# A change to a kernel

A Trainium2 kernel in Tile. Each change is traced through the code before it is run; then its result is given, and at the end why.

## The inputs

From the reference program:

~~~python
D_MODEL = 2048
BATCH = 1
SEQ = 256
DEPTH = 2
N_BRANCH = 4
BRANCH_W = D_MODEL // 4
RET_HEADS = 4
RET_DK = BRANCH_W // (2 * RET_HEADS)
RET_DV = BRANCH_W // RET_HEADS
RET_CHUNK = 128
ROPE_BASE = 10000.0
S5_GROUP = 16
S5_GROUPS = BRANCH_W // S5_GROUP
S5_STATE = 64
GLA_HEADS = 4
GLA_DK = BRANCH_W // (2 * GLA_HEADS)
GLA_DV = BRANCH_W // GLA_HEADS
GLA_RANK = 16
GLA_GATE_TEMP = 16.0
GLA_CHUNK = 16
POOL_WINDOWS = (2, 4, 8, 16)
POOL_GROUP = BRANCH_W // len(POOL_WINDOWS)
POOL_PAD = max(POOL_WINDOWS)
D_FF = 5504
CONV_W = 3
EPS = 1e-6
IN_SIZES = (
    RET_HEADS * RET_DK, RET_HEADS * RET_DK, RET_HEADS * RET_DV, BRANCH_W,
    BRANCH_W,
    GLA_HEADS * GLA_DK, GLA_HEADS * GLA_DK, GLA_HEADS * GLA_DV, BRANCH_W, GLA_RANK,
    BRANCH_W,
    N_BRANCH * D_MODEL,
)
N_IN = sum(IN_SIZES)
kernel_name = 'hybrid_gated_parallel_mixer'
~~~

The reference program's inputs, by name, type and shape:

~~~text
x: float32 [1, 256, 2048]
positions: int32 [1, 256]
norm_mix_g: float32 [2, 2048]
w_in: float32 [2, 2048, 12304]
s5_a_re: float32 [2, 32, 64]
s5_a_im: float32 [2, 32, 64]
s5_log_dt: float32 [2, 32]
s5_b_re: float32 [2, 32, 64, 16]
s5_b_im: float32 [2, 32, 64, 16]
s5_c_re: float32 [2, 32, 16, 64]
s5_c_im: float32 [2, 32, 16, 64]
s5_d: float32 [2, 512]
s5_w_glu: float32 [2, 512, 512]
gla_w_gate: float32 [2, 16, 256]
gla_b_gate: float32 [2, 256]
pool_w: float32 [2, 4, 128, 128]
pool_scale: float32 [2, 512]
w_branch: float32 [2, 4, 512, 2048]
w_out: float32 [2, 2048, 2048]
norm_ffn_g: float32 [2, 2048]
w_up: float32 [2, 2048, 11008]
conv_w: float32 [2, 3, 11008]
conv_b: float32 [2, 11008]
w_down: float32 [2, 5504, 2048]
final_g: float32 [2048]
~~~

## The kernel

This version passes the check below. Parts that the changes do not touch are left out, as marked.

~~~python
import math
from contextlib import ExitStack, contextmanager
from types import SimpleNamespace
import numpy as np
import concourse.bass as bass
from concourse import mybir
from concourse._compat import with_exitstack
F32 = mybir.dt.float32
F32R = mybir.dt.float32r
I32 = mybir.dt.int32
U8 = mybir.dt.uint8
AF = mybir.ActivationFunctionType
ALU = mybir.AluOpType
D = 2048
T = 256
DEPTH = 2
KD = D // 128
FF = 5504
KF = FF // 128
NIN = 12304
EPS = 1e-6
MAGIC = 12582912.0
CHUNK = 1024
C_RQ, C_RV, C_RG, C_SU, C_GQ, C_GV, C_GG, C_GR, C_PU, C_GATE = (
    0, 512, 1024, 1536, 2048, 2560, 3072, 3584, 3600, 4112)
VEC = {}
# ... lines 27 to 32 left out
NVEC = _n
CON = {}
# ... lines 35 to 39 left out
NCON = _n
NMSK = 512 + 7 * 256
NOSYNC = mybir.DependencyInfo(mybir.DependencyClass.NoSync, mybir.DependencyReason.DATA)
POOL_WIN = (2, 4, 8, 16)
C2PI = 6.283185307179586
PI_A = 6.28125
PI_B = float(np.float32(np.round((C2PI - PI_A) * 2.0 ** 21) / 2.0 ** 21))
PI_C = float(np.float32(C2PI - PI_A - PI_B))
# ... lines 48 to 51 left out
WLIM = 0.4999998
def constants():
    c = np.zeros((128, NCON), np.float32)
    def put(name, v):
        o, w = CON[name]
        c[:, o:o + w] = v
# ... lines 58 to 69 left out
    put("inv", np.tile(inv.astype(np.float32), 4)[:, None])
# ... lines 71 to 74 left out
    tt = np.arange(T, dtype=np.float64)[None, :]
    dec = []
# ... lines 77 to 84 left out
    for lv in range(7):
        L = 1 << lv
# ... lines 87 to 90 left out
def colmajor(v):
    v = np.asarray(v)
    n = v.shape[-1] // 128
    return np.ascontiguousarray(np.swapaxes(v.reshape(v.shape[:-1] + (n, 128)), -1, -2))
# ... lines 95 to 103 left out
    vec = np.zeros((DEPTH, 128, NVEC), np.float32)
    def put(name, v):
        o, w = VEC[name]
        vec[:, :, o:o + w] = v
# ... lines 108 to 121 left out
    sB = np.zeros((DEPTH, 128, 2, 4, 128), np.float32)
    sC = np.zeros((DEPTH, 128, 2, 16, 32), np.float32)
# ... lines 124 to 134 left out
def trunk(ctx: ExitStack, tc, d, outT, dbg=None):
    nc = tc.nc
    tc.cur_priority = 1000000
    PS = bass.MemoryType.PSUM
    MM = dict(skip_group_check=True)
    cpool = ctx.enter_context(tc.tile_pool(name="cpool", bufs=1))
    xpool = ctx.enter_context(tc.tile_pool(name="xpool", bufs=1))
    rawp = ctx.enter_context(tc.tile_pool(name="rawp", bufs=3))
    hip = ctx.enter_context(tc.tile_pool(name="hip", bufs=3))
    lop = ctx.enter_context(tc.tile_pool(name="lop", bufs=3))
    sm = ctx.enter_context(tc.tile_pool(name="sm", bufs=2))
    P = SimpleNamespace()
    @contextmanager
    def narrow(l):
        with ExitStack() as pools:
            for name in ("sp", "mp") if l == 0 else ("mp", "sp"):
                p = pools.enter_context(tc.tile_pool(name=f"{name}{l}", bufs=2, space=PS, reuse_waits="tile"))
                if name == "mp":
                    P.main = p
                else:
                    P.small = lambda tag="ps", sp=p: sp.tile([128, 512], F32, tag=tag, name=tag)
            yield
    @contextmanager
    def wide(l):
        with tc.tile_pool(name=f"mw{l}", bufs=4, space=PS, reuse_waits="tile") as P.main:
            P.small = lambda: P.main.tile([128, 2, 512], F32, tag="mp", name="ps")[:, 0, :]
            yield
    @contextmanager
    def later(delta):
        p = tc.cur_priority
        tc.cur_priority = p + delta
        yield
        tc.cur_priority = p
    con = cpool.tile([128, NCON], F32, name="con")
    with later(200):
        nc.scalar.dma_start(con, d["con"])
    msk = cpool.tile([128, NMSK], U8, name="msk")
    def C(name):
        o, w = CON[name]
        return con[:, o:o + w]
    ident, ones = C("ident"), C("ones")
    hpool = ctx.enter_context(tc.tile_pool(name="hpool", bufs=1))
    dpool = ctx.enter_context(tc.tile_pool(name="dpool", bufs=1, space=bass.MemoryType.DRAM))
    h = hpool.tile([128, KD, T], F32, tag="h", name="h")
    hsrc = d["xT"].rearrange("(k p) t -> p k t", p=128)
    def load_h(b):
        nc.sync.dma_start(h[:, 4 * b:4 * b + 4], hsrc[:, 4 * b:4 * b + 4])
    tt = nc.vector.tensor_tensor
    ts = nc.vector.tensor_scalar
    stt = nc.vector.scalar_tensor_tensor
    act = nc.scalar.activation
    ptt = nc.gpsimd.tensor_tensor
    pts = nc.gpsimd.tensor_scalar
    anchor = [None]
    def order(then):
        tc.add_manual_dep(then.ins, anchor[0].ins.name, NOSYNC, reason="order")
        return then
    def prio(offset=4000):
        return tc.high_priority(offset=offset)
    side = []
    def start(gen, wait=0):
        side.append([wait, gen])
    def pump():
        for s in list(side):
            s[0] -= 1
            if s[0] < 0:
                try:
                    s[0] = next(s[1]) - 1
                except StopIteration:
                    side.remove(s)
    def finish():
        while side:
            pump()
    def psmall():
        return P.small()
    def split(hi, lo, src):
        i = nc.scalar.copy(hi, src)
        tt(lo, src, hi.bitcast(F32), op=ALU.subtract)
        return i
    def split_scaled(hi, lo, src, c):
        nc.scalar.mul(hi, src, c)
        stt(lo, src, c, hi.bitcast(F32), op0=ALU.mult, op1=ALU.subtract)
    def vecs(l):
        v = sm.tile([128, NVEC], F32, tag="vec", name="vec")
        (nc.sync if l == 0 else nc.scalar).dma_start(v, d["vec"][l])
        def V(name, i=None, n=1):
            o, w = VEC[name]
            return v[:, o:o + w] if i is None else v[:, o + i:o + i + n]
        return V
    def load(kn, parts):
        w = sum(ap.shape[1] for ap in parts)
        raw = rawp.tile([128, CHUNK // w, w], F32, tag="raw", name="raw")
        n = 0
        for ap in parts:
            nc.sync.dma_start(raw[:, :kn, n:n + ap.shape[1]], ap.rearrange("(k p) n -> p k n", p=128))
            n += ap.shape[1]
        hi = hip.tile([128, CHUNK // w, w], F32R, tag="hi", name="hi")
        lo = lop.tile([128, CHUNK // w, w], F32R, tag="lo", name="lo")
        with prio():
            anchor[0] = split(hi[:, :kn], lo[:, :kn], raw[:, :kn])
        return hi, lo, n
    def mm_ws(kt, rows, X):
        ps = P.main.tile([128, 4, T], F32, tag="mp", name="mp")
        for c in range(0, kt, 2):
            hi, lo, n = load(2, rows(c * 128, (c + 2) * 128))
            for k in range(2):
                kk = c + k
                for j in range(n // 128):
                    sl = slice(j * 128, (j + 1) * 128)
                    for i, (a, b) in enumerate(((hi, 0), (hi, 1), (lo, 0))):
                        nc.tensor.matmul(ps[:, j, :], a[:, k, sl], X[:, kk, b, :],
                                         start=(kk == 0 and i == 0 and j % 2 == 0),
                                         stop=(kk == kt - 1 and i == 2), **MM)
            pump()
        return ps
    def mm_wide(kt, rows, X, step=2):
        pss = []
        for c in range(0, kt, step):
            kn = min(step, kt - c)
            hi, lo, n = load(kn, rows(c * 128, (c + kn) * 128))
            if c == 0:
                pss = [P.main.tile([128, 2, 2, T], F32, tag="mp", name="mp") for _ in range(n // 256)]
            for k in range(kn):
                kk = c + k
                for j in range(n // 128):
                    sl = slice(j * 128, (j + 1) * 128)
                    ps = pss[j // 2][:, j % 2]
                    nc.tensor.matmul(ps.rearrange("p a t -> p (a t)"), hi[:, k, sl],
                                     X[:, kk].rearrange("p a t -> p (a t)"),
                                     start=(kk == 0), stop=(kk == kt - 1), **MM)
                    nc.tensor.matmul(ps[:, 0], lo[:, k, sl], X[:, kk, 0, :],
                                     start=False, stop=(kk == kt - 1), **MM)
            pump()
        return pss
    def mm_xs(kt, rows, X):
        ps = P.main.tile([128, 2, 512], F32, tag="mp", name="mp")
        for c in range(0, kt, 2):
            hi, lo, n = load(2, rows(c * 128, (c + 2) * 128))
            for k in range(2):
                kk = c + k
                for j in range(2):
                    sl = slice(j * 128, (j + 1) * 128)
                    for i, (a, b) in enumerate(((0, hi), (0, lo), (1, hi))):
                        nc.tensor.matmul(ps[:, j, :], X[:, kk, a, sl], b[:, k, :],
                                         start=(kk == 0 and i == 0),
                                         stop=(kk == kt - 1 and i == 2), **MM)
            pump()
        return ps
    def norm_start():
        return sm.tile([128, T], F32, tag="ss", name="ss")
    def norm_part(b, h, ss, g, X):
        for k in range(4 * b, 4 * b + 4):
            if X is not None:
                with prio(3930 - 8 * k):
                    split_scaled(X[:, k, 0], X[:, k, 1], h[:, k, :], g[:, k:k + 1])
            with prio(3900 if b == 3 else 3800):
                if k == 0:
                    act(ss, h[:, k, :], AF.Square)
                else:
                    sq = sm.tile([128, T], F32, tag="sq", name="sq")
                    act(sq, h[:, k, :], AF.Square)
                    (tt if b == 3 else ptt)(ss, ss, sq, op=ALU.add)
    def residual(h, b, pss):
        with prio():
            for i, ps in enumerate(pss):
                m = slice(4 * b + 2 * i, 4 * b + 2 * i + 2)
                for a in range(2):
                    tt(h[:, m], h[:, m], ps[:, :, a], op=ALU.add)
    def norm_end(ss, R):
        ps = psmall()
        for t in range(2):
            nc.tensor.matmul(ps[:, t:t + 1], ss[:, t * 128:(t + 1) * 128], ones[:, 0:1],
                             start=True, stop=True, **MM)
        with prio():
            ms = sm.tile([128, 2], F32, tag="ms", name="ms")
            ts(ms, ps[:, 0:2], 1.0 / D, EPS, op0=ALU.mult, op1=ALU.add)
            R.r = sm.tile([128, 2], F32, tag="rc", name="rc")
            ptt(R.r, ms, C("mhalf")[:, 0:2], op=ALU.pow)
            dg = sm.tile([128, 2, 128], F32, tag="dg", name="dg", bufs=1)
            for t in range(2):
                ts(dg[:, t], ident, R.r[:, t:t + 1], None, op0=ALU.mult)
        yield 1
        ps2 = psmall()
        for t in range(2):
            nc.tensor.matmul(ps2[:, t * 128:(t + 1) * 128], ones, dg[:, t], start=(t == 0),
                             stop=True, **MM)
        with prio():
            R.rb = sm.tile([128, T], F32, tag="rb", name="rb")
            nc.scalar.copy(R.rb, ps2[:, :T])
    cosr = cpool.tile([128, T], F32, name="cosr")
    sinr = cpool.tile([128, T], F32, name="sinr")
    def rotary_tables(pool):
        pi = pool.tile([128, T], I32, tag="s_v", name="posi")
        nc.scalar.dma_start(pi, d["pos"])
        ang = pool.tile([128, T], F32, tag="s_k", name="ang")
        order(nc.vector.tensor_copy(ang, pi))
        ts(ang, ang, C("inv"), None, op0=ALU.mult)
        k = pool.tile([128, T], F32, tag="s_v", name="kk")
        ts(k, ang, INV2PI, MAGIC, op0=ALU.mult, op1=ALU.add)
        ts(k, k, MAGIC, None, op0=ALU.subtract)
        for c in (PI_A, PI_B, PI_C):
            stt(ang, k, -c, ang, op0=ALU.mult, op1=ALU.add)
        ts(ang, ang, -3.1415925, 3.1415925, op0=ALU.max, op1=ALU.min)
        act(sinr, ang, AF.Sin)
        act(cosr, ang, AF.Sin, scale=0.5)
        act(cosr, cosr, AF.Square)
        ts(cosr, cosr, -2.0, 1.0, op0=ALU.mult, op1=ALU.add)
    def bc(ap, n):
        return ap.unsqueeze(1).to_broadcast([128, n, T])
    def branch_tiles(pool):
        return pool.tile([128, 4, 2, T], F32R, tag="br", name="br", bufs=3)
    def head_out(pool, ops, sg, r, br):
        st = pool.tile([128, 8, 6], F32, tag="hst", name="hst", bufs=1)
        mv = pool.tile([128, 8, 2], F32, tag="hmv", name="hmv", bufs=1)
        for t in range(2):
            for i in range(4):
                nc.vector.bn_stats(st[:, 4 * t + i, :], ops[t][:, i * 128:(i + 1) * 128])
        for i in range(8):
            nc.vector.bn_aggr(mv[:, i, :], st[:, i, :])
        ve = pool.tile([128, 8], F32, tag="hve", name="hve", bufs=1)
        ts(ve, mv[:, :, 1], EPS, None, op0=ALU.add)
        rs = pool.tile([128, 8], F32, tag="hrs", name="hrs", bufs=1)
        ptt(rs, ve, C("mhalf")[:, 0:8], op=ALU.pow)
        y = pool.tile([128, 2, 512], F32, tag="k4", name="hy", bufs=6)
        for t in range(2):
            ts(rs[:, 4 * t:4 * t + 4], rs[:, 4 * t:4 * t + 4], r[:, t:t + 1], 0.5,
               op0=ALU.mult, op1=ALU.mult)
            for i in range(4):
                ts(y[:, t, i * 128:(i + 1) * 128], ops[t][:, i * 128:(i + 1) * 128],
                   mv[:, 4 * t + i, 0:1], rs[:, 4 * t + i:4 * t + i + 1],
                   op0=ALU.subtract, op1=ALU.mult)
        tt(y, y, sg, op=ALU.mult)
        yield 8
        for i in range(4):
            if i % 2 == 0:
                ps = psmall()
            for t in range(2):
                o = (i % 2) * T + t * 128
                nc.tensor.transpose(ps[:, o:o + 128], y[:, t, i * 128:(i + 1) * 128], ident)
            if i % 2 == 1:
                s = ps[:, :].rearrange("p (a t) -> p a t", a=2)
                split(br[:, i - 1:i + 1, 0], br[:, i - 1:i + 1, 1], s)
                yield 1
    def silu_gate(pool, ps, r):
        sg = pool.tile([128, 2, 512], F32, tag="k4", name="sg", bufs=6)
        rh = sm.tile([128, 2], F32, tag="rh", name="rh")
        ts(rh, r, 0.5, None, op0=ALU.mult)
        with prio():
            for t in range(2):
                act(sg[:, t], ps[:, t], AF.Tanh, scale=rh[:, t:t + 1])
                stt(sg[:, t], sg[:, t], 1.0, ps[:, t], op0=ALU.add, op1=ALU.mult)
        return sg
    def retention(pool, qk, rv, sg, r, br):
        rot = pool.tile([128, 4, T], F32, tag="k4", name="rot", bufs=6)
# ... lines 389 to 393 left out
            p3 = ps[:, :].rearrange("p (a t) -> p a t", a=2)
            tt(rot[:, 2 * a:2 * a + 2], p3, bc(sinr, 2), op=ALU.mult)
        tt(qk, qk, bc(cosr, 4), op=ALU.mult)
        ptt(rot, rot, qk, op=ALU.add)
        yield 4
        dec = pool.tile([128, 4, T], F32, tag="k4", name="dec", bufs=6)
        nc.scalar.dma_start(dec, d["decay"].rearrange("p (h t) -> p h t", h=4))
        P1 = pool.tile([128, 4, T], F32, tag="k4", name="P1", bufs=6)
        P2 = pool.tile([128, 4, 128], F32, tag="k2", name="P2", bufs=4)
        for a in range(2):
            pss = [psmall(), psmall()]
            for o, sc, t0 in ((0, slice(0, 128), 0), (T, slice(128, T), 128)):
                for j, ps in enumerate(pss):
                    b = slice(64 * j, 64 * j + 64)
                    nc.tensor.matmul(ps[:, o:o + T - t0], rot[b, 2 + a, sc], rot[b, a, t0:T],
                                     start=(o == 0), stop=True, **MM)
            for j, ps in enumerate(pss):
                tt(P1[:, 2 * a + j], ps[:, 0:T], dec[:, 2 * a + j, :], op=ALU.mult)
                tt(P2[:, 2 * a + j], ps[:, T:384], dec[:, 2 * a + j, 0:128], op=ALU.mult)
            yield 2
        ops = [psmall(), psmall()]
        for hd in range(4):
            e = slice(hd * 128, (hd + 1) * 128)
            nc.tensor.matmul(ops[0][:, e], P1[:, hd, 0:128], rv[:, 0, e], start=True, stop=True, **MM)
            nc.tensor.matmul(ops[1][:, e], P1[:, hd, 128:T], rv[:, 0, e], start=True, stop=False, **MM)
            nc.tensor.matmul(ops[1][:, e], P2[:, hd], rv[:, 1, e], start=False, stop=True, **MM)
        yield from head_out(pool, ops, sg, r, br)
    def gla(pool, l, V, qk, grT, gv, sg, r, br):
        wg = pool.tile([32, 256], F32, tag="k1", name="wg", bufs=1)
        for i in range(2):
            nc.scalar.dma_start(wg[16 * i:16 * i + 16], d["gla_w_gate"][l])
        ps = psmall()
        for a in range(2):
            nc.tensor.matmul(ps[:, a * T:(a + 1) * T], wg[:, a * 128:(a + 1) * 128], grT,
                             start=(a == 0), stop=True, **MM)
        Pm = pool.tile([128, 2 * T], F32, tag="k2", name="gP", bufs=4)
        Sm = pool.tile([128, 2 * T], F32, tag="k2", name="gS", bufs=4)
        for a in range(2):
            s = slice(a * T, (a + 1) * T)
            ts(Pm[:, s], ps[:, s], V("gb", a), 0.0, op0=ALU.add, op1=ALU.min)
            act(Sm[:, s], ps[:, s], AF.Abs, bias=V("gb", a))
        act(Sm, Sm, AF.Exp, scale=-1.0)
        act(Sm, Sm, AF.Ln, bias=1.0)
        tt(Pm, Pm, Sm, op=ALU.subtract)
        yield 4
        nc.gpsimd.memset(Sm, 0.0)
        A = pool.tile([128, 2, 512], F32, tag="k4", name="gA", bufs=6)
        nc.gpsimd.memset(A, 0.0)
        A2 = pool.tile([128, 2, T], F32, tag="k2", name="gA2", bufs=4)
        F = pool.tile([128, 2 * T], F32, tag="k2", name="gF", bufs=4)
        mo = 0
        pss = [psmall(), psmall()]
        for i in range(4):
            a, t = i // 2, slice((i % 2) * 128, (i % 2) * 128 + 128)
            for j, ps in enumerate(pss):
                b = slice(64 * j, 64 * j + 64)
                nc.tensor.matmul(ps[:, i * 128:(i + 1) * 128], qk[b, 2 + a, t], qk[b, a, t],
                                 start=True, stop=True, **MM)
        for j, ps in enumerate(pss):
            nc.vector.copy_predicated(A[:, j, :], msk[:, 0:512], ps[:, :])
        mo = 512
        q2 = qk[:, 0:2, :].rearrange("p a t -> p (a t)")
        k2 = qk[:, 2:4, :].rearrange("p a t -> p (a t)")
        for lv in range(8):
            L = 1 << lv
            def half(x, i):
                return x.rearrange("p (b c) -> p b c", c=2 * L)[:, :, i * L:(i + 1) * L]
            act(half(F, 0), half(Sm, 0), AF.Exp, scale=1.0 / 16)
            act(half(F, 1), half(Pm, 1), AF.Exp, scale=1.0 / 16)
            X = pool.tile([128, 2, T], F32, tag="k2", name="gX", bufs=4)
# ... lines 464 to 467 left out
            if lv < 7:
                nb = 2 * T // (2 * L)
                def blk(x):
                    return x.rearrange("p (b c) -> p b c", c=L)
                pss = [psmall(), psmall()]
# ... lines 473 to 477 left out
                for j, ps in enumerate(pss):
                    nc.vector.copy_predicated(half(A[:, j, :], 1), blk(msk[:, mo:mo + 256]), half(ps, 1))
                mo += 256
                def total(x, i):
                    return x.rearrange("p (b c) -> p b c", c=2 * L)[
                        :, :, (i + 1) * L - 1:(i + 1) * L].to_broadcast([128, nb, L])
                tt(half(Sm, 0), half(Sm, 0), total(Pm, 1), op=ALU.add)
                tt(half(Pm, 1), half(Pm, 1), total(Pm, 0), op=ALU.add)
            else:
                pss = [psmall(), psmall()]
                for a in range(2):
                    for j, ps in enumerate(pss):
                        b = slice(64 * j, 64 * j + 64)
                        nc.tensor.matmul(ps[:, a * 128:(a + 1) * 128], X[b, a, 0:128],
                                         X[b, a, 128:T], start=True, stop=True, **MM)
                for j, ps in enumerate(pss):
                    nc.vector.tensor_copy(A2[:, j, :], ps[:, 0:T])
        yield 2
        ops = [psmall(), psmall()]
        for hd in range(4):
            j, a = hd % 2, hd // 2
            e = slice(hd * 128, (hd + 1) * 128)
            a0 = 2 * a * 128
            nc.tensor.matmul(ops[0][:, e], A[:, j, a0:a0 + 128], gv[:, 0, e], start=True, stop=True, **MM)
            nc.tensor.matmul(ops[1][:, e], A2[:, j, a * 128:(a + 1) * 128], gv[:, 0, e],
                             start=True, stop=False, **MM)
            nc.tensor.matmul(ops[1][:, e], A[:, j, a0 + 128:a0 + 256], gv[:, 1, e],
                             start=False, stop=True, **MM)
        yield from head_out(pool, ops, sg, r, br)
    def pooling(pool, l, V, ps, rb, br):
        pw = pool.tile([128, 4, 128], F32, tag="k2", name="pw", bufs=4)
        nc.scalar.dma_start(pw, d["pool_w"][l])
        A = pool.tile([128, 4, 16 + T], F32, tag="k4", name="poA", bufs=6)
        B = pool.tile([128, 4, 16 + T], F32, tag="k4", name="poB", bufs=6)
        p = pool.tile([128, 4, T], F32, tag="k4", name="pop", bufs=6)
        with prio():
            tt(p, ps, bc(rb, 4), op=ALU.mult)
        nc.gpsimd.memset(A[:, :, 0:16], 0.0)
        nc.gpsimd.memset(B[:, :, 0:16], 0.0)
        W = 16 + T
        nc.gpsimd.tensor_copy(A[:, :, 16:], p)
        src, dst = A, B
        for g in range(4):
            s = 1 << g
            ptt(dst[:, g:, s:], src[:, g:, s:], src[:, g:, :W - s], op=ALU.add)
            tab = C("ptab")[:, 16 * g:16 * g + 16]
            ptt(dst[:, g, 16:32], dst[:, g, 16:32], tab, op=ALU.mult)
            nc.gpsimd.tensor_scalar(dst[:, g, 32:], dst[:, g, 32:], 1.0 / POOL_WIN[g], None, op0=ALU.mult)
            ptt(p[:, g, :], dst[:, g, 16:], p[:, g, :], op=ALU.subtract)
            src, dst = dst, src
        yield 24
        for a in range(2):
            po = psmall()
            o = [po[:, i * T:(i + 1) * T] for i in range(2)]
            for i in range(2):
                g = 2 * a + i
                nc.tensor.matmul(o[i], pw[:, g, :], p[:, g, :], start=(i == 0), stop=True, **MM)
            for i in range(2):
                g = 2 * a + i
                split_scaled(br[:, g, 0], br[:, g, 1], o[i], V("pscale", g))
    def s5_params(pool, l, V):
        sC = pool.tile([128, 2, 16, 32], F32, tag="s5t", name="sC", bufs=1)
        nc.scalar.dma_start(sC, d["sC"][l])
        sB = pool.tile([128, 2, 4, 128], F32, tag="sB", name="sB", bufs=1)
        nc.scalar.dma_start(sB, d["sB"][l])
        qs = pool.tile([128, 64, 16], F32, tag="qs", name="qs", bufs=1)
        cnt = [0]
        def t16():
            cnt[0] += 1
            return qs[:, cnt[0] - 1, :]
        def o2(a, b, op, out=None):
            out = t16() if out is None else out
            ptt(out, a, b, op=op)
            return out
        def o1(a, s1, op0, s2=None, op1=None, out=None):
            out = t16() if out is None else out
            if s2 is None:
                pts(out, a, s1, None, op0=op0)
            else:
                pts(out, a, s1, s2, op0=op0, op1=op1)
            return out
        M, S, AD = ALU.mult, ALU.subtract, ALU.add
        are, aim = V("are"), V("aim")
        dt = t16()
        order(ptt(dt, C("e"), V("ldt"), op=ALU.pow))
        mag = o2(C("e"), o2(are, dt, M), ALU.pow)
        th = o2(aim, dt, M)
# ... lines 565 to 582 left out
        order(act(sn, w, AF.Sin, scale=C2PI))
        cs = t16()
        order(act(cs, w, AF.Sin, scale=C2PI / 2))
# ... lines 586 to 593 left out
        cf = pool.tile([128, 2, 16, 32], F32, tag="cf", name="cf", bufs=1)
# ... lines 595 to 604 left out
    def s5(pool, outer, l, V, su, R):
        sB, cf, mag, fh, fl = (yield from s5_params(pool, l, V))
        io = C("iota")
        M, S, AD = ALU.mult, ALU.subtract, ALU.add
        y = outer.tile([128, 4, T], F32, tag="sy", name="sy", bufs=1)
        def tmp(tag, bufs=1):
            return pool.tile([128, T], F32, tag=tag, name=tag, bufs=bufs)
# ... lines 612 to 645 left out
        def outputs(q, xs):
            py = P.small("pbu")
            for ri in range(2):
                for i, x in enumerate(xs):
                    b = 32 * i
                    nc.tensor.matmul(py[b:b + 32, 0:T], cf[:, ri, 4 * q + i, :], x[ri], start=(ri == 0),
                                     stop=(ri == 1), tile_position=(0, b), **MM)
            stt(y[:, q, :], su[:, q, :], V("sd", q), py[:, 0:T], op0=M, op1=AD)
        xs = []
        for i in range(0, 16, 2):
            pss = [P.small("pbu"), P.small("pbu")]
            for ri in range(2):
                for j, ps in enumerate(pss):
                    q, b = (i + j) // 4, 32 * ((i + j) % 4)
                    nc.tensor.matmul(ps[:, ri * T:(ri + 1) * T], sB[b:b + 32, ri, q, :], su[b:b + 32, q, :],
                                     start=(ri == 0), stop=True, tile_position=(b, 0), **MM)
            xs += [states(i + j, ps) for j, ps in enumerate(pss)]
            yield 5
            if i % 4 == 0 and i > 0:
                outputs(i // 4 - 1, xs[i - 4:i])
            yield 5
        yield 4
        outputs(3, xs[12:16])
        g = pool.tile([128, 4, T], F32, tag="s5t", name="sg5", bufs=1)
        act(g, y, AF.Square)
        ts(g, g, 0.044715, 1.0, op0=M, op1=AD)
        tt(g, g, y, op=M)
        act(g, g, AF.Tanh, scale=math.sqrt(2.0 / math.pi))
        stt(y, g, 1.0, y, op0=AD, op1=M)
        R.yb = branch_tiles(outer)
        split(R.yb[:, :, 0], R.yb[:, :, 1], y)
        R.y = y
    def wcols(w, c0, n):
        return lambda r0, r1: [w[r0:r1, c0:c0 + n]]
    def new_x():
        return xpool.tile([128, KD, 2, T], F32R, tag="x", name="X")
    warm = sm.tile([128, 1], F32, tag="warm", name="warm", bufs=1)
    nc.vector.memset(warm, 0.0)
    act(warm, warm, AF.Tanh)
    ctx.enter_context(tc.manual_schedule(engines={mybir.EngineType.PE}))
    V = vecs(0)
    load_h(0)
    for b in range(1, 4):
        with later(110 + 20 * b):
            load_h(b)
    X = new_x()
    ss = norm_start()
    for b in range(4):
        norm_part(b, h, ss, V("gmix"), X)
    R = SimpleNamespace()
    start(norm_end(ss, R), 6)
    hsave = hsrc
    def mixer(l, V, X, R, outer, pool):
        win = d["w_in"][l]
        def proj(c):
            return mm_ws(KD, wcols(win, c, 512), X)
        def projx(c):
            return mm_xs(KD, wcols(win, c, 512), X)
        def gate(n, blk):
            ps = proj(C_GATE + n * D + blk * 512)
            th = outer.tile([128, 4, T], F32, tag="th", name="th", bufs=1)
            with prio():
                tt(th, ps, bc(R.rb, 4), op=ALU.mult)
                act(th, th, AF.Tanh, scale=0.5)
            return th
        def up(n, blk, br, th, m, first=False):
            ps = mm_ws(4, wcols(d["w_branch"][l, n], blk * 512, 512), br)
            with prio():
                if first:
                    stt(m, th, 1.0, ps, op0=ALU.add, op1=ALU.mult)
                else:
                    stt(th, th, 1.0, ps, op0=ALU.add, op1=ALU.mult)
                    ptt(m, m, th, op=ALU.add)
        ps = proj(C_PU)
        r, rb = R.r, R.rb
# ... lines 721 to 723 left out
        ps = proj(C_SU)
        su = outer.tile([128, 4, T], F32, tag="su", name="su")
        with prio():
            tt(su, ps, bc(rb, 4), op=ALU.mult)
        start(s5(pool, outer, l, V, su, R))
        if l == 0:
            rotary_tables(pool)
            mf = pool.tile([128, 576], F32, tag="k4", name="mf", bufs=6)
            nc.scalar.dma_start(mf, d["msk"])
            for lv in range(8):
                w = 128 if lv == 0 else 64
                o = 0 if lv == 0 else 64 * (lv + 1)
                nc.gpsimd.tensor_copy(msk[:, 4 * o:4 * (o + w)].rearrange("p (a c) -> p a c", a=4),
                                      mf[:, o:o + w].unsqueeze(1).to_broadcast([128, 4, w]))
        ps = proj(C_RQ)
        rqk = pool.tile([128, 4, T], F32, tag="k4", name="rqk", bufs=6)
        with prio():
            tt(rqk, ps, bc(rb, 4), op=ALU.mult)
        ps = projx(C_RV)
        rv = pool.tile([128, 2, 512], F32, tag="k4", name="rv", bufs=6)
        for t in range(2):
            with prio():
                nc.scalar.mul(rv[:, t], ps[:, t], r[:, t:t + 1])
        ps = projx(C_RG)
        sg = silu_gate(pool, ps, r)
        br_ret = branch_tiles(outer)
        start(retention(pool, rqk, rv, sg, r, br_ret))
        ps = proj(C_GQ)
        gqk = pool.tile([128, 4, T], F32, tag="k4", name="gqk", bufs=6)
        with prio():
            stt(gqk[:, 0:2], ps[:, 0:2], 0.125, bc(rb, 2), op0=ALU.mult, op1=ALU.mult)
            tt(gqk[:, 2:4], ps[:, 2:4], bc(rb, 2), op=ALU.mult)
        wgr = pool.tile([128, KD, 16], F32, tag="k1", name="wgr", bufs=1)
        nc.scalar.dma_start(wgr, d["w_gr"][l])
        gr2 = pool.tile([128, KD, 2, 16], F32R, tag="k2", name="gr2", bufs=4)
        split(gr2[:, :, 0], gr2[:, :, 1], wgr)
        ps = projx(C_GV)
        gv = pool.tile([128, 2, 512], F32, tag="k4", name="gv", bufs=6)
        with prio():
            for t in range(2):
                nc.scalar.mul(gv[:, t], ps[:, t], r[:, t:t + 1])
        ps = psmall()
        for k in range(KD):
            nc.tensor.matmul(ps[0:32, 0:T], gr2[:, k].rearrange("p a n -> p (a n)"), X[:, k, 0],
                             start=(k == 0), stop=False, **MM)
            nc.tensor.matmul(ps[0:16, 0:T], gr2[:, k, 0], X[:, k, 1], start=False, stop=(k == KD - 1), **MM)
        grT = pool.tile([32, T], F32, tag="grT", name="grT", bufs=1)
        with prio():
            tt(grT, ps[0:32, 0:T], rb[0:32, :], op=ALU.mult)
        ps = projx(C_GG)
# ... lines 774 to 776 left out
        mg = hpool.tile([128, KD, T], F32, tag="h", name="mg")
        for n, br in ((3, br_pool), (0, br_ret), (2, br_gla)):
            for blk in range(4):
                th = gate(n, blk)
                up(n, blk, br, th, mg[:, 4 * blk:4 * blk + 4, :], first=(n == 3))
        ps = mm_ws(4, wcols(d["s5_w_glu"][l], 0, 512), R.yb)
        y5 = R.y
        br_s5 = branch_tiles(outer)
        zt = pool.tile([128, 4, T], F32, tag="s5t", name="zt", bufs=1)
        act(zt, ps, AF.Tanh, scale=0.25)
        stt(y5, zt, 1.0, y5, op0=ALU.add, op1=ALU.mult)
        split_scaled(br_s5[:, :, 0], br_s5[:, :, 1], y5, 0.25)
        ths = [gate(1, 0)]
        return mg, gate, up, br_s5, ths
    for l in range(DEPTH):
        last = l + 1 == DEPTH
        with tc.tile_pool(name=f"mix{l}", bufs=1, reuse_waits="tile") as outer, ExitStack() as mixb:
            with narrow(l):
                with tc.tile_pool(name=f"mixa{l}", bufs=1, reuse_waits="tile") as pool:
                    mg, gate, up, br_s5, ths = mixer(l, V, X, R, outer, pool)
                pool = mixb.enter_context(tc.tile_pool(name=f"mixb{l}", bufs=1, reuse_waits="tile"))
                M = pool.tile([128, KD, 2, T], F32R, tag="m", name="M")
                for blk in range(4):
                    m = slice(4 * blk, 4 * blk + 4)
                    up(1, blk, br_s5, ths.pop(0), mg[:, m])
                    if blk < 3:
                        ths.append(gate(1, blk + 1))
                    with prio():
                        split_scaled(M[:, m, 0], M[:, m, 1], mg[:, m], 0.5)
            h = hpool.tile([128, KD, T], F32, tag="h", name="h")
            ss = norm_start()
            X = new_x()
            for blk in range(4):
                m = slice(4 * blk, 4 * blk + 4)
                nc.scalar.dma_start(h[:, m], hsave[:, m])
            widectx = wide(l)
            widectx.__enter__()
            for blk in range(4):
                residual(h, blk, mm_wide(KD, wcols(d["w_out"][l], blk * 512, 512), M))
                norm_part(blk, h, ss, V("gffn"), X)
            R = SimpleNamespace()
            start(norm_end(ss, R), 6)
        with tc.tile_pool(name=f"ffn{l}", bufs=1, reuse_waits="tile") as pool:
            G = pool.tile([128, KF, 2, T], F32R, tag="g", name="G")
            wup = d["w_up"][l]
            for b0 in range(0, KF, 2):
                nt = min(2, KF - b0)
                c0 = b0 * 128
                def rows(r0, r1):
                    return [wup[r0:r1, c0:c0 + nt * 128], wup[r0:r1, FF + c0:FF + c0 + nt * 128]]
                pss = mm_wide(KD, rows, X, 4 // nt)
                with prio():
                    u = pool.tile([128, 4, T], F32, tag="u", name="u")
                    uc = pool.tile([128, 4, T], F32, tag="uc", name="uc")
                    n = 2 * nt
                    for i, ps in enumerate(pss):
                        m = slice(2 * i, 2 * i + 2)
                        nc.scalar.copy(u[:, m], ps[:, :, 1])
                        tt(u[:, m], u[:, m], ps[:, :, 0], op=ALU.add)
                    tt(u[:, :n], u[:, :n], bc(R.rb, n), op=ALU.mult)
                    for j in range(n):
                        ci = b0 + j if j < nt else KF + b0 + j - nt
                        act(uc[:, j], u[:, j], AF.Identity, bias=V("cb", ci), scale=V("cw2", ci))
                        stt(uc[:, j, 1:], u[:, j, :T - 1], V("cw1", ci), uc[:, j, 1:], op0=ALU.mult, op1=ALU.add)
                        stt(uc[:, j, 2:], u[:, j, :T - 2], V("cw0", ci), uc[:, j, 2:], op0=ALU.mult, op1=ALU.add)
                    act(uc[:, :nt], uc[:, :nt], AF.Silu)
                    tt(uc[:, :nt], uc[:, :nt], uc[:, nt:n], op=ALU.mult)
                    split(G[:, b0:b0 + nt, 0], G[:, b0:b0 + nt, 1], uc[:, :nt])
            Vn = None if last else vecs(l + 1)
            ss = norm_start()
            X = None if last else new_x()
            if last:
                hg = xpool.tile([128, KD, T], F32, tag="x", name="hg")
            else:
                hsave = dpool.tile([128, KD, T], F32, tag="hs", name="hs")
            for blk in range(4):
                m = slice(4 * blk, 4 * blk + 4)
                residual(h, blk, mm_wide(KF, wcols(d["w_down"][l], blk * 512, 512), G))
                norm_part(blk, h, ss, None if last else Vn("gmix"), X)
                for k in range(4 * blk, 4 * blk + 4 if last else 0):
                    nc.scalar.mul(hg[:, k], h[:, k], V("gfin", k))
                if not last:
                    nc.scalar.dma_start(hsave[:, m], h[:, m])
            R = SimpleNamespace()
            start(norm_end(ss, R), 0 if last else 6)
            if last:
                finish()
        widectx.__exit__(None, None, None)
        V = Vn
    osrc = outT.rearrange("(k p) t -> p k t", p=128)
    for k in range(0, KD, 4):
        e = k + (2 if k < 12 else 4)
        tt(hg[:, k:e], hg[:, k:e], bc(R.rb, e - k), op=ALU.mult)
        if e < k + 4:
            ptt(hg[:, e:k + 4], hg[:, e:k + 4], bc(R.rb, k + 4 - e), op=ALU.mult)
        nc.sync.dma_start(osrc[:, k:k + 4], hg[:, k:k + 4])
def kernel(**inputs):
    import concourse.bacc as bacc
# ... lines 875 to 878 left out
    d = {n: nc.dram_tensor(n, a.shape, mybir.dt.from_np(a.dtype), kind="ExternalInput").ap()
         for n, a in arrays.items()}
    out = nc.dram_tensor("outT", (D, T), F32, kind="ExternalOutput").ap()
    with tile.TileContext(nc) as tc:
        trunk(tc, d, out)
    res = run_bass_kernel_spmd(nc, [arrays], core_ids=[0])
# ... lines 885 to 887 left out
~~~

## The check

Each version is built for the chip and then run in the instruction-level simulator with its race detector on. The run must end, and the outputs must be finite and agree with the reference within bounds. A version can fail by a data race, a semaphore race, a deadlock, NaN or inf, wrong values, a read of memory that it has not written, or a refusal by the build. The simulator fills memory that was never written with NaN and refuses most reads of bytes that still belong to an earlier tile. Tile gives a tile its slot at its first write; tiles of one tag take their slots in the order in which the code first writes them, while other ready work may be reordered; a deadlock over slots is found when the kernel is built. The race detector takes semaphore waits and drains, with what follows from them, as order. Queue order serves between TensorE's matmuls and transposes, except in the row-tile case below; on another engine it does not order a compute instruction's write after an earlier compute instruction's read, whatever the distance. It also counts as data races, when nothing orders them, two engines on one PSUM bank and 32-partition quadrant, reads included; two matmuls from different row tiles of one tiling mode into one bank and quadrant; and two Pool instructions in which different Q7 cores both read or both write the same 16 partitions, the cores being counted from each operand's start partition. A wait on an engine's compute instruction covers its earlier compute instructions. Most reads of SBUF or PSUM bytes last written under another tensor's name are refused, padding included.

## Change 1, to the kernel above

~~~diff
--- before.py
+++ after.py
@@ -166,8 +166,9 @@
         yield
         tc.cur_priority = p
     con = cpool.tile([128, NCON], F32, name="con")
-    with later(200):
-        nc.scalar.dma_start(con, d["con"])
+    def load_con():
+        order(nc.scalar.dma_start(con, d["con"]))
+        yield 0
     msk = cpool.tile([128, NMSK], U8, name="msk")
     def C(name):
         o, w = CON[name]
@@ -177,8 +178,8 @@
     dpool = ctx.enter_context(tc.tile_pool(name="dpool", bufs=1, space=bass.MemoryType.DRAM))
     h = hpool.tile([128, KD, T], F32, tag="h", name="h")
     hsrc = d["xT"].rearrange("(k p) t -> p k t", p=128)
-    def load_h(b):
-        nc.sync.dma_start(h[:, 4 * b:4 * b + 4], hsrc[:, 4 * b:4 * b + 4])
+    def load_h(a, b):
+        nc.sync.dma_start(h[:, a:b], hsrc[:, a:b])
     tt = nc.vector.tensor_tensor
     ts = nc.vector.tensor_scalar
     stt = nc.vector.scalar_tensor_tensor
@@ -216,7 +217,12 @@
         stt(lo, src, c, hi.bitcast(F32), op0=ALU.mult, op1=ALU.subtract)
     def vecs(l):
         v = sm.tile([128, NVEC], F32, tag="vec", name="vec")
-        (nc.sync if l == 0 else nc.scalar).dma_start(v, d["vec"][l])
+        if l == 0:
+            nc.sync.dma_start(v[:, 0:KD], d["vec"][l, :, 0:KD])
+            with later(150):
+                nc.sync.dma_start(v[:, KD:], d["vec"][l, :, KD:])
+        else:
+            order(nc.scalar.dma_start(v, d["vec"][l]))
         def V(name, i=None, n=1):
             o, w = VEC[name]
             return v[:, o:o + w] if i is None else v[:, o + i:o + i + n]
@@ -226,12 +232,22 @@
         raw = rawp.tile([128, CHUNK // w, w], F32, tag="raw", name="raw")
         n = 0
         for ap in parts:
-            nc.sync.dma_start(raw[:, :kn, n:n + ap.shape[1]], ap.rearrange("(k p) n -> p k n", p=128))
+            src = ap.rearrange("(k p) n -> p k n", p=128)
+            dst = raw[:, :kn, n:n + ap.shape[1]]
+            if anchor[0] is None:
+                for k in range(kn):
+                    nc.sync.dma_start(dst[:, k], src[:, k])
+            else:
+                nc.sync.dma_start(dst, src)
             n += ap.shape[1]
         hi = hip.tile([128, CHUNK // w, w], F32R, tag="hi", name="hi")
         lo = lop.tile([128, CHUNK // w, w], F32R, tag="lo", name="lo")
         with prio():
-            anchor[0] = split(hi[:, :kn], lo[:, :kn], raw[:, :kn])
+            if anchor[0] is None:
+                for k in range(kn):
+                    anchor[0] = split(hi[:, k], lo[:, k], raw[:, k])
+            else:
+                anchor[0] = split(hi[:, :kn], lo[:, :kn], raw[:, :kn])
         return hi, lo, n
     def mm_ws(kt, rows, X):
         ps = P.main.tile([128, 4, T], F32, tag="mp", name="mp")
@@ -253,7 +269,7 @@
             kn = min(step, kt - c)
             hi, lo, n = load(kn, rows(c * 128, (c + kn) * 128))
             if c == 0:
-                pss = [P.main.tile([128, 2, 2, T], F32, tag="mp", name="mp") for _ in range(n // 256)]
+                pss = [P.main.tile([128, 2, 2, T], F32, tag="mp", name="mp") for _ in range((n + 255) // 256)]
             for k in range(kn):
                 kk = c + k
                 for j in range(n // 128):
@@ -282,24 +298,25 @@
         return ps
     def norm_start():
         return sm.tile([128, T], F32, tag="ss", name="ss")
-    def norm_part(b, h, ss, g, X):
-        for k in range(4 * b, 4 * b + 4):
+    def norm_part(ks, h, ss, g, X):
+        for k in ks:
             if X is not None:
                 with prio(3930 - 8 * k):
                     split_scaled(X[:, k, 0], X[:, k, 1], h[:, k, :], g[:, k:k + 1])
-            with prio(3900 if b == 3 else 3800):
+            with prio(3900 if k >= 12 else 3800):
                 if k == 0:
                     act(ss, h[:, k, :], AF.Square)
                 else:
                     sq = sm.tile([128, T], F32, tag="sq", name="sq")
                     act(sq, h[:, k, :], AF.Square)
-                    (tt if b == 3 else ptt)(ss, ss, sq, op=ALU.add)
-    def residual(h, b, pss):
-        with prio():
-            for i, ps in enumerate(pss):
-                m = slice(4 * b + 2 * i, 4 * b + 2 * i + 2)
+                    (tt if k >= 12 else ptt)(ss, ss, sq, op=ALU.add)
+    def residual(h, k, e, pss):
+        with prio():
+            for ps in pss:
+                n = min(2, e - k)
                 for a in range(2):
-                    tt(h[:, m], h[:, m], ps[:, :, a], op=ALU.add)
+                    tt(h[:, k:k + n], h[:, k:k + n], ps[:, :n, a], op=ALU.add)
+                k += n
     def norm_end(ss, R):
         ps = psmall()
         for t in range(2):
@@ -325,7 +342,7 @@
     sinr = cpool.tile([128, T], F32, name="sinr")
     def rotary_tables(pool):
         pi = pool.tile([128, T], I32, tag="s_v", name="posi")
-        nc.scalar.dma_start(pi, d["pos"])
+        order(nc.scalar.dma_start(pi, d["pos"]))
         ang = pool.tile([128, T], F32, tag="s_k", name="ang")
         order(nc.vector.tensor_copy(ang, pi))
         ts(ang, ang, C("inv"), None, op0=ALU.mult)
@@ -397,7 +414,7 @@
         ptt(rot, rot, qk, op=ALU.add)
         yield 4
         dec = pool.tile([128, 4, T], F32, tag="k4", name="dec", bufs=6)
-        nc.scalar.dma_start(dec, d["decay"].rearrange("p (h t) -> p h t", h=4))
+        order(nc.scalar.dma_start(dec, d["decay"].rearrange("p (h t) -> p h t", h=4)))
         P1 = pool.tile([128, 4, T], F32, tag="k4", name="P1", bufs=6)
         P2 = pool.tile([128, 4, 128], F32, tag="k2", name="P2", bufs=4)
         for a in range(2):
@@ -421,7 +438,7 @@
     def gla(pool, l, V, qk, grT, gv, sg, r, br):
         wg = pool.tile([32, 256], F32, tag="k1", name="wg", bufs=1)
         for i in range(2):
-            nc.scalar.dma_start(wg[16 * i:16 * i + 16], d["gla_w_gate"][l])
+            order(nc.scalar.dma_start(wg[16 * i:16 * i + 16], d["gla_w_gate"][l]))
         ps = psmall()
         for a in range(2):
             nc.tensor.matmul(ps[:, a * T:(a + 1) * T], wg[:, a * 128:(a + 1) * 128], grT,
@@ -506,7 +523,7 @@
         yield from head_out(pool, ops, sg, r, br)
     def pooling(pool, l, V, ps, rb, br):
         pw = pool.tile([128, 4, 128], F32, tag="k2", name="pw", bufs=4)
-        nc.scalar.dma_start(pw, d["pool_w"][l])
+        order(nc.scalar.dma_start(pw, d["pool_w"][l]))
         A = pool.tile([128, 4, 16 + T], F32, tag="k4", name="poA", bufs=6)
         B = pool.tile([128, 4, 16 + T], F32, tag="k4", name="poB", bufs=6)
         p = pool.tile([128, 4, T], F32, tag="k4", name="pop", bufs=6)
@@ -537,9 +554,9 @@
                 split_scaled(br[:, g, 0], br[:, g, 1], o[i], V("pscale", g))
     def s5_params(pool, l, V):
         sC = pool.tile([128, 2, 16, 32], F32, tag="s5t", name="sC", bufs=1)
-        nc.scalar.dma_start(sC, d["sC"][l])
+        order(nc.scalar.dma_start(sC, d["sC"][l]))
         sB = pool.tile([128, 2, 4, 128], F32, tag="sB", name="sB", bufs=1)
-        nc.scalar.dma_start(sB, d["sB"][l])
+        order(nc.scalar.dma_start(sB, d["sB"][l]))
         qs = pool.tile([128, 64, 16], F32, tag="qs", name="qs", bufs=1)
         cnt = [0]
         def t16():
@@ -684,14 +701,14 @@
     act(warm, warm, AF.Tanh)
     ctx.enter_context(tc.manual_schedule(engines={mybir.EngineType.PE}))
     V = vecs(0)
-    load_h(0)
-    for b in range(1, 4):
-        with later(110 + 20 * b):
-            load_h(b)
+    load_h(0, 2)
+    for b, p in ((2, 107), (4, 130), (8, 160), (12, 190)):
+        with later(p):
+            load_h(b, 4 * (b // 4) + 4)
+    start(load_con())
     X = new_x()
     ss = norm_start()
-    for b in range(4):
-        norm_part(b, h, ss, V("gmix"), X)
+    norm_part(range(KD), h, ss, V("gmix"), X)
     R = SimpleNamespace()
     start(norm_end(ss, R), 6)
     hsave = hsrc
@@ -729,7 +746,7 @@
         if l == 0:
             rotary_tables(pool)
             mf = pool.tile([128, 576], F32, tag="k4", name="mf", bufs=6)
-            nc.scalar.dma_start(mf, d["msk"])
+            order(nc.scalar.dma_start(mf, d["msk"]))
             for lv in range(8):
                 w = 128 if lv == 0 else 64
                 o = 0 if lv == 0 else 64 * (lv + 1)
@@ -754,7 +771,7 @@
             stt(gqk[:, 0:2], ps[:, 0:2], 0.125, bc(rb, 2), op0=ALU.mult, op1=ALU.mult)
             tt(gqk[:, 2:4], ps[:, 2:4], bc(rb, 2), op=ALU.mult)
         wgr = pool.tile([128, KD, 16], F32, tag="k1", name="wgr", bufs=1)
-        nc.scalar.dma_start(wgr, d["w_gr"][l])
+        order(nc.scalar.dma_start(wgr, d["w_gr"][l]))
         gr2 = pool.tile([128, KD, 2, 16], F32R, tag="k2", name="gr2", bufs=4)
         split(gr2[:, :, 0], gr2[:, :, 1], wgr)
         ps = projx(C_GV)
@@ -811,9 +828,9 @@
                 nc.scalar.dma_start(h[:, m], hsave[:, m])
             widectx = wide(l)
             widectx.__enter__()
-            for blk in range(4):
-                residual(h, blk, mm_wide(KD, wcols(d["w_out"][l], blk * 512, 512), M))
-                norm_part(blk, h, ss, V("gffn"), X)
+            for k in range(0, KD, 4):
+                residual(h, k, k + 4, mm_wide(KD, wcols(d["w_out"][l], k * 128, 512), M))
+                norm_part(range(k, k + 4), h, ss, V("gffn"), X)
             R = SimpleNamespace()
             start(norm_end(ss, R), 6)
         with tc.tile_pool(name=f"ffn{l}", bufs=1, reuse_waits="tile") as pool:
@@ -849,13 +866,14 @@
                 hg = xpool.tile([128, KD, T], F32, tag="x", name="hg")
             else:
                 hsave = dpool.tile([128, KD, T], F32, tag="hs", name="hs")
-            for blk in range(4):
-                m = slice(4 * blk, 4 * blk + 4)
-                residual(h, blk, mm_wide(KF, wcols(d["w_down"][l], blk * 512, 512), G))
-                norm_part(blk, h, ss, None if last else Vn("gmix"), X)
-                for k in range(4 * blk, 4 * blk + 4 if last else 0):
-                    nc.scalar.mul(hg[:, k], h[:, k], V("gfin", k))
-                if not last:
+            for k, n in ((0, 4), (4, 4), (8, 4), (12, 3), (15, 1)) if last else ((0, 4), (4, 4), (8, 4), (12, 4)):
+                m = slice(k, k + n)
+                residual(h, k, k + n, mm_wide(KF, wcols(d["w_down"][l], k * 128, n * 128), G, 8 // n))
+                norm_part(range(k, k + n), h, ss, None if last else Vn("gmix"), X)
+                if last:
+                    for i in range(k, k + n):
+                        nc.scalar.mul(hg[:, i], h[:, i], V("gfin", i))
+                else:
                     nc.scalar.dma_start(hsave[:, m], h[:, m])
             R = SimpleNamespace()
             start(norm_end(ss, R), 0 if last else 6)
~~~

### Trace

**Step 1. The hunks in order.**
- `load_con` becomes a generator that loads `con` (SBUF, cpool), behind an `order` edge.
- `load_h(a, b)` takes slab bounds for `h`.
- `vecs`: layer 0 loads `v` as columns 0:KD and KD:. Layer 1 loads it with `order`.
- `load`: while `anchor[0]` is None, there is one DMA and one split per k (tags raw, hi, lo).
- `mm_wide`: the PSUM tile count becomes `(n + 255) // 256`.
- `norm_part(ks, ...)` and `residual(h, k, e, pss)` are indexed by k.
- `order` is added to the DMAs of pos, decay, gla_w_gate, pool_w, sC, sB, msk and w_gr.
- Start-up: five h loads, `start(load_con())`, and one `norm_part` call.
- The w_out loop steps by k. The last w_down is cut (0,4),(4,4),(8,4),(12,3),(15,1), with step `8 // n`.

**Step 2. Is `con` written before its first reader, and is `anchor[0]` set when `order` runs?**
`order` reads `anchor[0].ins`, which would fail on None. `start(load_con())` only appends `[0, gen]`, so the body does not run there. The first `pump()` is inside `mm_ws` of `proj(C_PU)`, after `load` has set the anchor and after the chunk-0 matmuls. At that pump `s[0]` goes 0 to -1 and the DMA is traced. Pump 2 raises StopIteration and removes the entry. The loop runs over `list(side)`, so `norm_end` is not skipped.

`norm_end` has wait 6. Pumps 1 to 6 bring it to 0, and pump 7 brings it to -1 and runs the first part, which reads `ones`, `ident` and `mhalf`. The `con` DMA was traced at pump 1, so Tile sees a read after a write. `yield 1` gives 0, and pump 8 runs the second part. `proj(C_PU)` has c = 0, 2, ..., 14, which is 8 pumps, so `r, rb = R.r, R.rb` finds both. `norm_part` reads only `h` and `v`. `ident` and `ones` at definition are only access patterns. No earlier reader exists in the printed lines.

**Step 3. Can an `order` edge close a cycle?**
Each edge runs from the new DMA back to `anchor[0]`, the ScalarE copy of the latest split, which was traced earlier. That copy needs its raw DMA and a hi slot, which is freed by matmuls of earlier chunks. Those matmuls use data traced earlier still. For sC at the start of s5, the anchor is the split of the current chunk; nothing that split or its slot needs reads sC. For `wg`, `dec`, `pw`, `wgr`, `mf` and `posi` the same direction holds: every added edge points backwards in trace order. The left-out lines of s5_params and mixer may hold further uses, but they receive no new edge. `vecs(1)` is called in the layer-0 FFN, between the w_up and w_down loops, with the anchor long set. All of these DMAs are issued from nc.scalar, the anchor's engine. No cycle forms.

**Step 4. Do the two halves of `v` cover it?**
`v[:, 0:KD]` and `v[:, KD:]` split all NVEC columns at 16, and the DRAM sides match. The offsets in VEC are left out. Whatever column gmix starts at, both DMAs are traced before `V("gmix")` is read, so Tile waits on whichever covers it. Priority moves timing only.

**Step 5. First `load`.**
w=512, so raw is [128, 2, 512] and kn=2. `dst` is `raw[:, :2, 0:512]`. k=0 and k=1 each move [128, 512], and `src[:, k]` has rows k*128 + p, as in the whole DMA. In the split, the None test is evaluated once, before the inner loop, so k=1 is also split although the anchor is set after k=0. hi[:,0], hi[:,1], lo[:,0] and lo[:,1] are all written before `a[:, k, sl]` reads them. The second load takes the whole-chunk branch.

**Step 6. The h loads.**
`load_h(0, 2)` is followed by b=2 giving 2:4, b=4 giving 4:8, b=8 giving 8:12 and b=12 giving 12:16. All 16 slabs are written once, and all are traced before `norm_part(range(KD), ...)`. In `norm_part` the test `k >= 12` selects the same slabs as b == 3. k=0 writes `ss`, and k=1..15 add to it.

**Step 7. Tile count in `mm_wide`.**
n=512 gives 767//256 = 2. n=256, the single FFN tail block, gives 511//256 = 1. n=384 gives 639//256 = 2, with j=0,1 in pss[0] and j=2 in `pss[1][:, 0]`. n=128 gives 1.

Each `pss[j // 2][:, j % 2]` is 2*256*4 = 2048 bytes, one bank. The Trainium skill's PSUM page says a starting matmul clears the written bits of the whole bank. Here each bank has one group, the lo matmul carries start=False after the hi matmul of kk=0, and TensorE writes land in issue order. So the sum is sound.

**Step 8. Does anything read the unwritten part of the odd tiles?**
`residual(h, 12, 15, pss)`: the first ps has n = min(2, 3) = 2 and updates h[:, 12:14], then k=14. The second has n = min(2, 1) = 1, so `ps[:, :1, a]` reads `[128, 1, T]` from the written bank and updates h[:, 14:15]. `residual(h, 15, 16, pss)` has n=1 and updates slab 15. For w_out, k=0, 4, 8, 12 gives pairs 0:2, 2:4 and so on, as before. The never-written bank of these tiles is never read. Each VectorE add has one PSUM input, which is legal.

**Step 9. Shapes in the new w_down pieces.**
For n=3, step is 8//3 = 2 and w=384. `CHUNK // w` = 2, so raw is [128, 2, 384] and kn <= 2. The trips are c=0, a middle c=20, and the last c=42 with kn=1.

For n=1, step is 8 and w=128. `CHUNK // w` = 8, so hi is [128, 8, 128], the same 4096 bytes as before. c = 0, 8, 16, 24, 32 have kn=8, and c=40 has kn = min(8, 3) = 3, with rows 5120:5504 ending exactly at FF. Columns are 1536:1920 and 1920:2048, ending at D. `stop` fires at kk=42. For n=4 the step is 2, the old default. The split covers `[:, :kn]`, and the matmuls read only k < kn.

**Step 10. PSUM slots under `wide`.**
bufs=4 at two banks each fills all 8 banks. The last five pieces take 2+2+2+2+1 tiles, then `norm_end` takes one and one. The single tile of piece (15,1) needs a slot from piece (8,4), whose residual adds depend only on matmuls already issued. The two norm tiles reuse the second slot of (8,4) and the first of (12,3), also read by earlier residuals. None of these waits points forward in PE's fixed order. `finish()` drains the generator, so `R.rb` exists for the tail.

**Step 11. Remaining names.**
`hg[:, i]` is written for i = 0..15 across the five pieces. When not last, the four pieces write all of `hsave` before layer 1 reads it. No printed closure depends on the reused trunk names `k`, `n`, `i` and `p`: `rows` uses only `wup`, `c0` and `nt`.

**Step 12. Weighing.**
No fault was found. The riskiest new access is `con`, now written from inside a generator. It is closed by `start(load_con())` standing before `start(norm_end(ss, R), 6)` with wait 0, so its DMA is traced six pumps before the first read. Next comes the half-filled PSUM tile of the 384-column piece, closed by `n = min(2, e - k)`. The left-out lines leave a small residue. The forecast is that the version passes.

Verdict before the run: it passes the check (chance of passing: 93 in 100).

### Result

The version passed the check.

## Why change 1 passed

A near version read memory that it had not written, or went out of bounds:

~~~text
RuntimeError: Attempt to read data for psum tensor mp_29870 (id: 320) accessed memory that's potentially conflicting with
  - mp_28874 (line 272, id: 316)
~~~

From that version to this one:

~~~diff
--- before.py
+++ after.py
@@ -311,8 +311,8 @@
                     act(sq, h[:, k, :], AF.Square)
                     (tt if k >= 12 else ptt)(ss, ss, sq, op=ALU.add)
-    def residual(h, k, pss):
+    def residual(h, k, e, pss):
         with prio():
             for ps in pss:
-                n = min(2, KD - k)
+                n = min(2, e - k)
                 for a in range(2):
                     tt(h[:, k:k + n], h[:, k:k + n], ps[:, :n, a], op=ALU.add)
@@ -830,5 +830,5 @@
             widectx.__enter__()
             for k in range(0, KD, 4):
-                residual(h, k, mm_wide(KD, wcols(d["w_out"][l], k * 128, 512), M))
+                residual(h, k, k + 4, mm_wide(KD, wcols(d["w_out"][l], k * 128, 512), M))
                 norm_part(range(k, k + 4), h, ss, V("gffn"), X)
             R = SimpleNamespace()
@@ -869,5 +869,5 @@
             for k, n in ((0, 4), (4, 4), (8, 4), (12, 3), (15, 1)) if last else ((0, 4), (4, 4), (8, 4), (12, 4)):
                 m = slice(k, k + n)
-                residual(h, k, mm_wide(KF, wcols(d["w_down"][l], k * 128, n * 128), G, 8 // n))
+                residual(h, k, k + n, mm_wide(KF, wcols(d["w_down"][l], k * 128, n * 128), G, 8 // n))
                 norm_part(range(k, k + n), h, ss, None if last else Vn("gmix"), X)
                 if last:
~~~

The weakest place is the PSUM tile that the 384-column piece `(12, 3)` only half fills. With n = 384, `(n + 255) // 256` gives two tiles. Column blocks j = 0 and 1 fill both banks of the first, and j = 2 fills only `pss[1][:, 0]`, so the second bank still holds the bytes of the slot's earlier tile.

In `residual`, `n = min(2, e - k)` with e = 15 and k = 14 gives 1. Only `ps[:, :1, a]` is read, and only slab 14 is updated. Slab 15 gets its sum from the piece `(15, 1)`.

The near version had `n = min(2, KD - k)`. At k = 14 that is 2, so `ps[:, :2, a]` read the unwritten bank and would have added it to slab 15. Every other piece, and every w_out call, gives the same n under both forms. The message fits: `mp_29870` (id 320) is read where bytes of `mp_28874` (id 316) remain. Likely these are the second tile of `(12, 3)` and that of `(4, 4)`, four tiles earlier in the four-slot pool; the message does not name the pieces.

The deciding rule, that most reads of bytes still belonging to an earlier tile are refused, this one among them, comes from the check and the message. What a chip would do with the near version was not run.

The trace in hindsight. The forecast was right. Step 8 decided it: it ran `residual(h, 12, 15, pss)` to the second tile, where min(2, 1) = 1, and found the unwritten bank never read. Step 7 had placed j = 2 in `pss[1][:, 0]`. The pump counts, the last chunk 5120:5504 and the nine tiles of the five pieces recount correctly. Step 4 holds whatever the left-out VEC offsets are; steps 2 and 3 rested on printed lines only, with parts of `s5_params` and `mixer` unseen. The pass settles for the simulator that no earlier reader of `con` exists there, and for the build that no cycle through the added `order` edges does.

To carry over. When a loop over full blocks is cut into uneven pieces, run the consumer on the last, partly filled PSUM tile of each piece, and check that its read width is bounded by that piece's end and not by the whole tensor's.
